# A change to a kernel

A Trainium2 kernel in Tile. Each change is traced through the code before it is run; then its result is given, and at the end why.

## The inputs

From the reference program:

~~~python
D_MODEL = 1024
BATCH = 1
SEQ = 2048
DEPTH = 1
CTX_LEN = 256
GRID_W = 64
RET_HEADS = 4
RET_DK = 128
RET_DV = 128
RET_CHUNK = 128
RET_W = RET_HEADS * RET_DV
RET_SCALE = RET_DK ** -0.5
ATT_HEADS = 8
ATT_KV_HEADS = 2
ATT_GROUP = ATT_HEADS // ATT_KV_HEADS
ATT_HD = 64
ATT_W = ATT_HEADS * ATT_HD
ATT_SCALE = ATT_HD ** -0.5
Q_BLOCK = 128
MIX_W = RET_W + ATT_W
D_FF = 4 * D_MODEL
ROPE_BASE = 10000.0
EPS = 1e-6
RQ_OFF = 0
RK_OFF = RQ_OFF + RET_HEADS * RET_DK
RV_OFF = RK_OFF + RET_HEADS * RET_DK
RG_OFF = RV_OFF + RET_W
AQ_OFF = RG_OFF + RET_W
AK_OFF = AQ_OFF + ATT_W
AV_OFF = AK_OFF + ATT_KV_HEADS * ATT_HD
D_IN = AV_OFF + ATT_KV_HEADS * ATT_HD
SPLIT_IDX = [RK_OFF, RV_OFF, RG_OFF, AQ_OFF, AK_OFF, AV_OFF]
kernel_name = "hybrid_retention_gqa_dit_layer"
_drawn_inputs = setup_inputs
def setup_inputs(seed: int = 0) -> dict:
    key = jax.random.key(seed)
    ks = jax.random.split(key, 17)
    f32 = jnp.float32
    nrm = lambda k, shape, s: jax.random.normal(k, shape, f32) * s
    base_rate = -(5.0 + jnp.arange(RET_HEADS, dtype=f32)) * np.float32(np.log(2.0))
    return {
        "x": nrm(ks[0], (BATCH, SEQ, D_MODEL), 1.0),
        "c": nrm(ks[1], (BATCH, D_MODEL), 1.0),
        "ctx": nrm(ks[2], (BATCH, CTX_LEN, D_MODEL), 1.0),
        "c_ctx": nrm(ks[3], (D_MODEL,), 1.0),
        "w_mod": nrm(ks[4], (DEPTH, D_MODEL, 6 * D_MODEL), 0.01),
        "b_mod": nrm(ks[5], (DEPTH, 6 * D_MODEL), 0.02),
        "norm1_g": 1.0 + nrm(ks[6], (DEPTH, D_MODEL), 0.02),
        "norm2_g": 1.0 + nrm(ks[7], (DEPTH, D_MODEL), 0.02),
        "w_in": nrm(ks[8], (DEPTH, D_MODEL, D_IN), D_MODEL ** -0.5),
        "w_out": nrm(ks[9], (DEPTH, MIX_W, D_MODEL), MIX_W ** -0.5),
        "ret_log_rate": base_rate[None, None, :] + nrm(ks[10], (DEPTH, 2, RET_HEADS), 0.05),
        "ret_gn_g": 1.0 + nrm(ks[11], (DEPTH, RET_W), 0.02),
        "q_norm_g": 1.0 + nrm(ks[12], (DEPTH, ATT_HD), 0.02),
        "k_norm_g": 1.0 + nrm(ks[13], (DEPTH, ATT_HD), 0.02),
        "w_ff1": nrm(ks[14], (DEPTH, D_MODEL, D_FF), D_MODEL ** -0.5),
        "w_ff2": nrm(ks[15], (DEPTH, D_FF, D_MODEL), D_FF ** -0.5),
        "final_norm_g": 1.0 + nrm(ks[16], (D_MODEL,), 0.02),
    }
def setup_inputs(seed=0):
    import zlib
    import numpy as np
    out = dict(_drawn_inputs(seed))
    spreads = {}
    factors = {'ctx': 4.538,
     'c_ctx': 7.475,
     'norm1_g': 8.0,
     'norm2_g': 8.0,
     'ret_gn_g': 8.0,
     'q_norm_g': 8.0,
     'k_norm_g': 8.0,
     'final_norm_g': 2.86}
    for name, (base, spread) in spreads.items():
        noise = np.random.default_rng([zlib.crc32(name.encode()), seed]).standard_normal(out[name].shape)
        drawn = base * np.exp(spread * noise) if base else spread * noise
        out[name] = jnp.asarray(drawn.astype(out[name].dtype))
    for name, factor in factors.items():
        out[name] = (out[name] * factor).astype(out[name].dtype)
    return out
~~~

## The kernel

This version passes the check below. Parts that the changes do not touch are left out, as marked.

~~~python
import math
from contextlib import ExitStack
import numpy as np
import concourse.bass as bass
import concourse.tile as tile
from concourse import mybir
from concourse._compat import with_exitstack
from concourse.masks import make_identity
F32 = mybir.dt.float32
F32R = mybir.dt.float32r
F16 = mybir.dt.float16
BF16 = mybir.dt.bfloat16
# ... lines 13 to 15 left out
AX = mybir.AxisListType
PSUM = bass.MemoryType.PSUM
DRAM = bass.MemoryType.DRAM
P = 128
D = 1024
KT = D // P
SEQ = 2048
CTX = 256
NT = SEQ // P
# ... lines 25 to 28 left out
HD = 64
DFF = 4096
EPS = 1e-6
# ... lines 32 to 36 left out
C_RQ, C_RK, C_RV, C_RG, C_AQ, C_AKV = 0, 512, 1024, 1536, 2048, 2560
# ... lines 38 to 42 left out
def layer_kernel(ctx: ExitStack, tc: tile.TileContext, a: dict, out: bass.AP):
    nc = tc.nc
    mm = nc.tensor.matmul
    const = ctx.enter_context(tc.tile_pool(name="const", bufs=1, reuse_waits="tile"))
# ... lines 47 to 49 left out
    def split(hi, lo, src, eng=None):
        nc.scalar.activation(hi, src, AF.Copy)
        (eng or nc.vector).tensor_tensor(lo, src, f32(hi), op=ALU.subtract)
    def split16(hi, lo, src, eng=None):
        nc.scalar.activation(hi, src, AF.Copy)
        (eng or nc.vector).tensor_tensor(lo, src, hi, op=ALU.subtract)
    half = const.tile([P, 8], F32, name="half")
    nc.gpsimd.memset(half, -0.5)
    def rsqrt(pool, src, n, scale, tag):
        v, y = (pool.tile([P, 8], F32, name=f"r{x}_{tag}", tag=f"r{x}")[:, :n] for x in "vy")
        nc.gpsimd.tensor_scalar(v, src, scale, EPS, op0=ALU.mult, op1=ALU.add)
        nc.gpsimd.tensor_tensor(y, v, half[:, :n], op=ALU.pow)
        return y
    def scratch(name, n, shape, dtype=F32):
        return [dram.tile(shape, dtype, name=f"{name}{i}", tag=f"{name}{i}") for i in range(n)]
    rk_d = scratch("rk", NK, [P, 512])
    rv_d = scratch("rv", NK, [P, 512])
    rg_d = scratch("rg", NT, [P, 512])
    aq_d = scratch("aq", NT, [P, 2, 4, P], F16)
    qt_d = scratch("qt", NT, [P, 512])
    kt_d = scratch("kt", NT, [P, 512])
    av_d = dram.tile([P, 2, NK, HD], F32, name="av", tag="av")
    sf_d = scratch("sf", NT, [P, 512])
    vm_d = dram.tile([P], F32, name="vm", tag="vm")
    sm_d = dram.tile([P, 6], F32, name="smd", tag="smd")
# ... lines 75 to 81 stand in the diff
    s1 = const.tile([P, 2, KT], F32, name="s1")
    a2 = const.tile([P, KT], F32, name="a2")
    s2 = const.tile([P, KT], F32, name="s2")
# ... lines 85 to 91 stand in the diff
        nc.vector.tensor_scalar_max(x, x, 1e-15)
        nc.vector.tensor_single_scalar(x.bitcast(I32), x.bitcast(I32), 0x7F800000, op=ALU.bitwise_and)
    keep = ctx.enter_context(ExitStack())
    kp = keep.enter_context(tc.tile_pool(name="kp", bufs=1, reuse_waits="tile"))
    ks = kp.tile([P, 2, NK * P], F16, name="ks")
    wv = kp.tile([P, 2, NK, VW + 1], F16, name="wv")
# ... lines 98 to 101 left out
    class Group:
        def __init__(self, n, t, g):
            self.n, self.t, self.g = n, t, g
            self.p, self.hi, self.lo, self.s, self.m = {}, {}, {}, {}, {}
        def load(self, pool=None, tag="qr", bufs=4):
            self.qr = (pool or qp).tile([P, 2, 4, P], F16, name="qr", tag=tag, bufs=bufs)
# ... lines 108 to 124 left out
        def maximum(self, i):
            h, r = i // 9, i % 9
            m = self.m.pop(i)
            if r < 8:
                src, dst = m, self.nm[:, h, r // 4, r % 4 : r % 4 + 1]
            else:
                src, dst = m.rearrange("p (e k) -> p e k", e=2), self.nm[:, h, :, 4]
# ... lines 132 to 137 left out
        def turn(self):
# ... lines 139 to 143 left out
        def rows2(self):
            lo = self.qr[96:, 1]
# ... lines 146 to 156 left out
        def cast(self, j):
            hi = self.hi[j] = pp.tile([P, 2, 512], F16, name="phi", tag="phi")
            nc.scalar.activation(hi, self.p[j], AF.Copy)
        def low(self, j, i=None):
            if i in (None, 0):
                self.lo[j] = pp.tile([P, 2, 512], F16, name="plo", tag="plo")
            lo, p, hi = self.lo[j], self.p[j], self.hi[j]
# ... lines 164 to 167 left out
        def values(self, j):
# ... lines 169 to 172 left out
            hi, lo = self.hi.pop(j), self.lo.pop(j)
# ... lines 174 to 188 left out
        def combine(self, ats):
            if self.g == 0:
                ats[self.t] = room_tile("ma")
            at = ats[self.t][:, 4 * HD * self.g : 4 * HD * (self.g + 1)]
# ... lines 193 to 197 left out
    with ExitStack() as st:
        xp = st.enter_context(tc.tile_pool(name="xp", bufs=4, reuse_waits="tile"))
        tp = st.enter_context(tc.tile_pool(name="tp", bufs=2, reuse_waits="tile"))
        hp = st.enter_context(tc.tile_pool(name="hp", bufs=6, reuse_waits="tile"))
        wp = st.enter_context(tc.tile_pool(name="wp", bufs=6, reuse_waits="tile"))
        sg = st.enter_context(tc.tile_pool(name="sg", bufs=3, reuse_waits="tile"))
        op = st.enter_context(tc.tile_pool(name="op", bufs=2, reuse_waits="tile"))
        sm = st.enter_context(tc.tile_pool(name="sm", bufs=3, reuse_waits="tile"))
        one = st.enter_context(tc.tile_pool(name="one", bufs=1, reuse_waits="tile"))
        psM = st.enter_context(tc.tile_pool(name="psM", bufs=1, space=PSUM, reuse_waits="tile"))
        psT = st.enter_context(tc.tile_pool(name="psT", bufs=2, space=PSUM, reuse_waits="tile"))
        psO = st.enter_context(tc.tile_pool(name="psO", bufs=5, space=PSUM, reuse_waits="tile"))
# ... lines 210 to 226 left out
            def __init__(self, q, b):
                self.q, self.w = q, {}
                self.b = b[:, q % 2 * self.W : (q % 2 + 1) * self.W]
# ... lines 230 to 267 left out
            def add(i, k):
                w = x.pop((i, k))
                if k == 0:
                    x["acc"] = one.tile([P, 512], F32, name="macc", tag="mb")
                for r in range(2):
                    c, acc = cc[:, k + r, :1], x["acc"]
                    if k + r == 0:
                        nc.vector.tensor_scalar_mul(acc, w[:, r], c)
                    else:
                        nc.vector.scalar_tensor_tensor(acc, w[:, r], c, acc, op0=ALU.mult, op1=ALU.add)
                if (i, k) != (1, KT - 2):
                    load(*((i, k + 2) if k + 2 < KT else (1, 0)))
# ... lines 280 to 282 left out
                    x["ps"] = psM.tile([P, 512], F32, name="mps", tag="mps")
# ... lines 284 to 314 left out
            ss = sm.tile([P, k], F32, name="ss", tag=f"ss{k}", bufs=2)
# ... lines 316 to 319 left out
                junk = tp.tile([P, D], BF16, name="junk", tag="junk", bufs=1)
# ... lines 321 to 356 left out
            hi = wp.tile([P, 2, 512], F32R, name="whi", tag="whi")
            lo = wp.tile([P, 2, 512], F32R, name="wlo", tag="wlo")
# ... lines 359 to 362 left out
        g2 = one.tile([P, 2, 2, HD], F32, name="g2")
# ... lines 364 to 380 left out
            t1 = op.tile([P, 512], F32, name="t1", tag="t1")
            t2 = op.tile([P, 512], F32, name="t2", tag="t2")
# ... lines 383 to 409 left out
        later = []
        def post(col, kind, i, ps):
# ... lines 412 to 419 left out
                y = op.tile([P, 512], F32, name="ys", tag="ys")
# ... lines 421 to 446 left out
                y = op.tile([P, 512], F32, name="ys", tag="ys")
# ... lines 448 to 457 left out
                y = op.tile([P, 512], F32, name="ys", tag="ys")
# ... lines 459 to 472 left out
            else:
# ... lines 474 to 489 left out
                def turn(kn=kn):
# ... lines 491 to 495 left out
        def value_parts():
# ... lines 497 to 513 left out
            def scale():
# ... lines 515 to 539 left out
        def ff_scales():
            x = {}
            def spread():
                w = xp.tile([P, D], F32, name="fs", tag="x", bufs=6)
# ... lines 544 to 558 left out
            def scales():
                b = x["b"] = sm.tile([P, 16], F32, name="fsb", tag="fsb", bufs=1)
                nc.vector.tensor_reduce(
                    b[:, 10:16], x["m"].rearrange("p (q a) -> p a q", a=6), axis=AX.X, op=ALU.max
                )
                nc.vector.tensor_copy(b[:, :4], b[:, 10:14])
                w1, w2, ma, ms, h, c = (b[:, i : i + 1] for i in range(6))
                nc.vector.scalar_tensor_tensor(h, ma, 32.0, ms, op0=ALU.mult, op1=ALU.add)
                nc.vector.tensor_scalar_mul(h, h, 1.001)
                nc.vector.tensor_tensor(c, ma, ms, op=ALU.add)
                nc.vector.scalar_tensor_tensor(c, w1, 1025.0, c, op0=ALU.mult, op1=ALU.mult)
                for v in (w1, w2, h, c):
                    binade(v)
                nc.vector.reciprocal(b[:, 6:7], h)
                nc.vector.tensor_scalar_mul(b[:, 6:7], b[:, 6:7], 4096.0)
                for v in (a2, s2):
                    nc.vector.tensor_scalar_mul(v, v, b[:, 6:7])
                nc.vector.reciprocal(sc1, w1)
                nc.vector.tensor_scalar_mul(sc1, sc1, 4096.0)
                nc.vector.reciprocal(b[:, 7:8], c)
# ... lines 579 to 593 stand in the diff
                nc.vector.tensor_reduce(m, g, axis=AX.X, op=ALU.max, apply_absolute_value=True)
                for v in (w, y, m):
                    binade(v)
                nc.vector.tensor_scalar_mul(y, y, 2.0**-10)
                nc.vector.tensor_tensor(gns[:, 0:1], y, y, op=ALU.mult)
# ... lines 599 to 602 left out
                nc.vector.reciprocal(t, sco)
                for i, v in enumerate((y, inv)):
                    h = xp.tile([P, D], F32, name="fh", tag="x", bufs=6)
                    nc.vector.tensor_scalar(h, g, t, v, op0=ALU.mult, op1=ALU.mult)
                    nc.sync.dma_start(g1_d[i].unsqueeze(0), h[:1])
            return [spread, scales, output_scales]
        def decay_tables():
            x = {}
            def load():
                x["rel"] = xp.tile([P, 4, P], F32, name="rel", tag="x", bufs=6)
                nc.sync.dma_start(x["rel"], a["rel"])
                w = x["w"] = xp.tile([P, D], F32, name="dw", tag="x", bufs=6)
                nc.sync.dma_start(w[:, :8], a["ret_log_rate"][0].rearrange("a b -> (a b)").partition_broadcast(P))
                nc.sync.dma_start(w[:, 8:10], a["pos"])
            def rates():
                w = x["w"]
                lr, u, w1, ln, z, zz, lg, big = (w[:, 8 * i : 8 * i + 8] for i in (0, 2, 3, 4, 5, 6, 7, 8))
# ... lines 620 to 648 left out
            def rest():
# ... lines 650 to 667 left out
        def products(ps, h, w, width, ks):
            hi, lo = h
            for k in ks:
                wh, wl = (x[:, k % 2, :width] for x in w[k // 2])
# ... lines 672 to 674 left out
        def start():
# ... lines 676 to 678 left out
            pairs = [load_x(G[i : i + 2]) for i in range(0, len(G), 2)]
            hs, w, begun, raw = new_h(G), [], {}, []
# ... lines 681 to 720 left out
        hs, w, begun = start()
# ... lines 722 to 779 left out
        for fn in later:
            fn()
    attn = ctx.enter_context(ExitStack())
    side = ctx.enter_context(ExitStack())
    def pool(stack, name, bufs=1, **kw):
        return stack.enter_context(tc.tile_pool(name=name, bufs=bufs, reuse_waits="tile", **kw))
# ... lines 786 to 791 left out
    sm = pool(side, "sm2", 3, side="right")
    xp = pool(side, "wx", 2, side="right")
    banks = ctx.enter_context(ExitStack())
# ... lines 795 to 810 left out
    def bank(i, shape=(P, 4, P)):
        return psX.tile(list(shape), F32, name=f"bank{i}", tag=f"bank{i}")
    events = {}
    def on(k, phase, fn, *args):
        events.setdefault((k, phase), []).append((fn, args))
    def run(k, phase):
        for fn, args in events.pop((k, phase), ()):
# ... lines 818 to 823 left out
        while what not in settled:
            link()
    def rsqrt_chain(src, n, scale, tag, chain=chain, eps=EPS):
        v, y = (sm.tile([P, n], F32, name=f"c{x}_{tag}", tag=f"c{x}_{tag}") for x in "vy")
        chain.append(lambda: nc.gpsimd.tensor_scalar(v, src, scale, eps, op0=ALU.mult, op1=ALU.add))
        chain.append(lambda: nc.gpsimd.tensor_tensor(y, v, half[:, :n], op=ALU.pow))
        return y
# ... lines 831 to 868 left out
    def room_tile(tag, dtype=F32, shape=(P, 512)):
        return rp.tile(list(shape), dtype, name=tag, tag=tag, bufs=BUFS.get(tag, 1))
# ... lines 871 to 911 left out
            nc.vector.tensor_tensor(new("at", c), x.pop(("ps", c)), dT, op=ALU.mult)
# ... lines 913 to 944 left out
            nc.gpsimd.tensor_tensor(o, o, x["gate", c], op=ALU.mult)
# ... lines 946 to 988 left out
    rest = []
    def rest_steps(n):
        for _ in range(min(n, len(rest))):
            fn, *args = rest.pop(0)
            fn(*args)
# ... lines 994 to 998 left out
        def fetch(k, n):
            w = xp.tile([P, 2, 512], F32, name="wos", tag="xr", bufs=3)
            src = a["w_out"][0, k * P : (k + 2) * P, n * 512 : (n + 1) * 512]
            nc.sync.dma_start(w, src.rearrange("(k p) n -> p k n", p=P))
            w_[k, n], w_[k + 1, n] = w[:, 0], w[:, 1]
        def gate(k, n):
            g = w_["g", k // 4][:, n * 512 : (n + 1) * 512]
            nc.gpsimd.tensor_tensor(w_[k, n], w_[k, n], g, op=ALU.mult)
        def part(k, n, i):
            c = slice(n * 512, (n + 1) * 512)
            if i == 0:
                nc.scalar.activation(wo[:, k, 0, c], w_[k, n], AF.Copy)
            else:
                nc.vector.tensor_tensor(wo[:, k, 1, c], w_[k, n], wo[:, k, 0, c], op=ALU.subtract)
# ... lines 1013 to 1023 left out
    def output_tile(t, k, last):
# ... lines 1025 to 1032 left out
                nc.tensor.transpose(y["ps"][:, q], src[:, q * P : (q + 1) * P], ident)
        def part(w, i):
            y[w, i] = room_tile(w + "hl"[i], F16, (P, 4, P))
            if i == 0:
                nc.scalar.activation(y[w, 0], y["ps"], AF.Copy)
            else:
                nc.vector.tensor_tensor(y[w, 1], y["ps"], y[w, 0], op=ALU.subtract)
        def product(n, k):
# ... lines 1041 to 1043 left out
            hi, lo = y[w, 0][:, k % 4], y[w, 1][:, k % 4]
            wh, wl = (wo[:, k, i, n * 512 : (n + 1) * 512] for i in range(2))
# ... lines 1046 to 1048 left out
        def add(n):
            c = slice(n * 512, (n + 1) * 512)
            xc = y["x"][:, c]
            nc.vector.scalar_tensor_tensor(xc, y["acc", n], sco, xc, op0=ALU.mult, op1=ALU.add)
        def square(n):
            if n == 0:
                y["ss"] = sm.tile([P, 2], F32, name="ss", tag="ss")
            c = slice(n * 512, (n + 1) * 512)
            junk = xp.tile([P, 512], F32, name="junk", tag="u")
            nc.scalar.activation(junk, y["x"][:, c], AF.Square, accum_out=y["ss"][:, n : n + 1])
        def store_x():
            nc.sync.dma_start(x1_d[t], y["x"])
        def root():
            ss = y["ss"]
# ... lines 1063 to 1071 left out
                nc.tensor.transpose(y["ps"][:, i], y["x"][:, (4 * q + i) * P : (4 * q + i + 1) * P], ident)
# ... lines 1073 to 1075 left out
            nc.vector.tensor_tensor(u, y["ps"], bc(a2[:, s].unsqueeze(2), [P, 4, P]), op=ALU.mult)
# ... lines 1077 to 1092 left out
        for j, at in enumerate(places):
# ... lines 1094 to 1096 left out
        made = k + places[15] + 1
# ... lines 1098 to 1100 left out
        on(made + 1, "late", root)
        on(made + 4, "late", norm)
        if last:
            for q in range(2):
                rest.extend([(f, q) for f in (transpose_x, modulate, shift_, store_h)])
            return made, made + 5
        for q in range(2):
            at = k + (31 if t == 1 else 27) + q
            on(at, "pe", transpose_x, q)
            on(at + 1, "early", modulate, q)
            on(at + 1, "late", shift_, q)
            on(at + 2, "dma", store_h, q)
        return made, at + 3
    halves = [list(range(NT - 1, NT // 2 - 1, -1)), list(range(NT // 2 - 1, -1, -1))]
    def h_pair(hf, j):
        x = {}
        def fetch(g):
            w = xp.tile([P, KT, P], F32, name="hb", tag="hb", bufs=2)
            nc.sync.dma_start(w, h2_d[halves[hf][j + 4 * g]])
            x[f"b1{g + 1}"], x[f"b2{g + 1}"] = w[:, :4], w[:, 4:]
        def add(to, p, q, at=None):
# ... lines 1122 to 1141 stand in the diff
    done = attention()
    retention(24)
    output_weights(44)
    for n, t in enumerate(range(NT - 1, -1, -1)):
        made_at, last = output_tile(t, R0 + 43 + RF * n, n == NT - 1)
        if t in halves[0][4:]:
# ... lines 1148 to 1342 stand in the diff
                run(k, phase)
# ... lines 1344 to 1437 stand in the diff
    def freqs(n):
        return (np.float32(10000.0) ** (-np.arange(n, dtype=f) / f(n))).astype(f)
    ang = (t[:, None] * freqs(64)).astype(f)
    c, s = np.cos(ang).astype(f), np.sin(ang).astype(f)
    ret = np.stack([np.concatenate([c, c], 1), np.concatenate([-s, s], 1)], 1)
    row = np.repeat(np.arange(SEQ // 64, dtype=f), 64)
    col = np.tile(np.arange(64, dtype=f), SEQ // 64)
# ... lines 1445 to 1482 left out
~~~

## The check

Each version is built for the chip and then run in the instruction-level simulator with its race detector on. The run must end, and the outputs must be finite and agree with the reference within bounds. A version can fail by a data race, a semaphore race, a deadlock, NaN or inf, wrong values, a read of memory that it has not written, or a refusal by the build. The simulator fills memory that was never written with NaN and refuses most reads of bytes that still belong to an earlier tile. Tile gives a tile its slot at its first write; tiles of one tag take their slots in the order in which the code first writes them, while other ready work may be reordered; a deadlock over slots is found when the kernel is built.

## Change 1, to the kernel above

~~~diff
--- before.py
+++ after.py
@@ -75,7 +75,9 @@
     g1_d = [dram.tile([D], F32, name=f"g1d{i}", tag=f"g1d{i}") for i in range(2)]
     h2_d = scratch("h2", NT, [P, KT, P])
     x1_d = scratch("x1", NT, [P, D])
-    hf_d = [scratch(f"hf{i}", 7, [P, 2, 4, 512], F16) for i in range(2)]
+    hf_d = scratch("hf", 7, [P, 2, 4, 512], F16)
+    u_d = [scratch(f"u{i}", 2, [4, P, 4, 4, P]) for i in range(4)]
+    wf_d = [scratch(f"wf{i}", 7, [P, 4, 2, 512], F16) for i in range(4)]
     gs_d = dram.tile([D], F32, name="gs", tag="gs")
     gate_d = [dram.tile([D], F32, name=f"gate{r}", tag=f"gate{r}") for r in range(2)]
     a1 = const.tile([P, 2, KT], F32, name="a1")
@@ -85,7 +87,7 @@
     wmx = const.tile([P, 88], F32, name="wmx")
     sc1 = const.tile([P, 1], F32, name="sc1")
     scu = const.tile([P, 1], F32, name="scu")
-    sc2 = const.tile([P, 1], F32, name="sc2")
+    scw = const.tile([P, 1], F32, name="scw")
     gns = const.tile([P, 2], F32, name="gns")
     sco = const.tile([P, 1], F32, name="sco")
     def binade(x):
@@ -579,15 +581,13 @@
                 nc.vector.tensor_scalar_mul(b[:, 7:8], b[:, 7:8], 64.0)
                 nc.vector.tensor_tensor(scu, h, w1, op=ALU.mult)
                 nc.vector.scalar_tensor_tensor(scu, scu, 2.0**-24, b[:, 7:8], op0=ALU.mult, op1=ALU.mult)
-                g, m = x["g", 1], b[:, 8:9]
-                nc.vector.tensor_reduce(m, g, axis=AX.X, op=ALU.max, apply_absolute_value=True)
-                binade(m)
-                nc.vector.scalar_tensor_tensor(w2, m, 2.0, w2, op0=ALU.mult, op1=ALU.mult)
-                nc.vector.reciprocal(m, w2)
-                nc.vector.tensor_scalar(g, g, m, 8192.0, op0=ALU.mult, op1=ALU.mult)
+                nc.vector.reciprocal(scw, w2)
+                nc.vector.tensor_scalar_mul(scw, scw, 4096.0)
+                g, t = x["g", 1], b[:, 8:9]
+                nc.vector.tensor_tensor(t, c, c, op=ALU.mult)
+                nc.vector.tensor_scalar_mul(t, t, 2.0**-24)
+                nc.vector.tensor_scalar(g, g, t, w2, op0=ALU.mult, op1=ALU.mult)
                 nc.sync.dma_start(gs_d.unsqueeze(0), g[:1])
-                nc.vector.tensor_tensor(sc2, c, c, op=ALU.mult)
-                nc.vector.scalar_tensor_tensor(sc2, sc2, 2.0**-25, w2, op0=ALU.mult, op1=ALU.mult)
             def output_scales():
                 b, g = x["b"], x["g", 0]
                 w, y, m, t = (b[:, i : i + 1] for i in (14, 15, 8, 9))
@@ -1122,20 +1122,24 @@
             x[to] = x[at] if at else xp.tile([P, 4, P], F32, name="hs", tag="hu", bufs=3)
             nc.gpsimd.tensor_tensor(x[to], x[p], x[q], op=ALU.subtract)
         def form(i, w):
+            if hf == 1:
+                f = hs[1, i][:, :, :, j * P : (j + 1) * P]
+                split16(f[:, 0], f[:, 1], x[w], nc.gpsimd if i % 2 else nc.vector)
+                return
             f = xp.tile([P, 2, 4, P], F16, name="hp", tag="hp", bufs=2)
             split16(f[:, 0], f[:, 1], x[w], nc.gpsimd)
             x["made"] = i, f
         def store():
             if "made" in x:
                 i, f = x.pop("made")
-                nc.sync.dma_start(hf_d[hf][i][:, :, :, j * P : (j + 1) * P], f)
+                nc.sync.dma_start(hf_d[i][:, :, :, j * P : (j + 1) * P], f)
         steps = [(fetch, 0), (fetch, 1), (add, "t1", "b12", "b11"), (form, 0, "b11"), (add, "t2", "b22", "t1")]
         steps += [(form, 5, "t1"), (add, "t3", "b22", "b12", "b12"), (form, 1, "t2"), (add, "t4", "b21", "t2", "t1")]
         steps += [(form, 3, "b21"), (form, 2, "t3"), (form, 6, "b22"), (form, 4, "t4")]
         def step(fn, *at):
             store()
             fn(*at)
-        return [lambda at=at: step(*at) for at in steps] + [store]
+        return [lambda at=at: step(*at) for at in steps] + [store] * (hf == 0)
     for i in range(3):
         on(18 + i, "begin", more_keys, 0, i)
         on(26 + 4 * i, "late", more_keys, 1, i)
@@ -1148,195 +1152,353 @@
             for i, step in enumerate(h_pair(0, 11 - t)):
                 on(last + (2 + i if i < 2 else 4 + 2 * i), "dma" if i < 2 else "late", step)
     FB = 256
-    NF = FB // P
     NB = DFF // FB
-    NM = NT // 2
+    AHEAD = 6
+    ITEMS = [(b, (0,)) for b in range(AHEAD)] + [(b, (0, 1)) for b in range(AHEAD, NB)]
+    ITEMS += [(b, (1,)) for b in range(AHEAD)]
+    PLACE = {b % NB: ((b - AHEAD) // 4, (b - AHEAD) % 4) for b in range(AHEAD, AHEAD + NB)}
     ff = {}
     early_ff = ctx.enter_context(ExitStack())
     late_ff = ctx.enter_context(ExitStack())
+    class Ring:
+        def __init__(self, *slots):
+            self.slots, self.n = [], 0
+            for slot in slots:
+                self.extend(*slot)
+        def extend(self, pool, tag, n):
+            self.slots += [(pool, tag, n)] * n
+            self.n = 0
+        def tile(self, shape, dtype, name):
+            pool, tag, n = self.slots[self.n % len(self.slots)]
+            self.n += 1
+            return pool.tile(list(shape), dtype, name=name, tag=tag, bufs=n)
+    hs = {}
     def open_early():
         attn.close()
         keep.close()
-        ff["h"] = pool(early_ff, "fh", 7)
-        ff["w1"] = pool(early_ff, "fw", 7)
-        ff["r"] = pool(early_ff, "fr")
-        ff["ps1"] = pool(early_ff, "fp1", 4, space=PSUM)
+        ff["h"] = [pool(early_ff, "fh0", 7)]
+        ff["w"] = Ring((pool(early_ff, "fw"), "w", 7))
+        ff["r"] = Ring((pool(early_ff, "fr"), "r", 6))
+        ff["ps"] = Ring((pool(early_ff, "fp1", space=PSUM), "p", 4))
     def open_late():
         room.close()
-        ff["w2"] = pool(late_ff, "fw2", 4, side="right")
-        ff["s"] = pool(late_ff, "fs", 4, side="right")
-        ff["up"] = pool(late_ff, "fq", 6, side="right")
-        ff["a"] = pool(late_ff, "fa", 8, side="right")
-        ff["x"] = pool(late_ff, "fx", 1, side="right")
+        ff["h"].append(pool(late_ff, "fh1", 7, side="right"))
+        ff["w"].extend(pool(late_ff, "fw2", side="right"), "w", 3)
+        ff["r"].extend(pool(late_ff, "fr2", side="right"), "r", 5)
+        ff["ps"].extend(pool(late_ff, "fp2", space=PSUM), "p", 2)
         ff["sm"] = pool(late_ff, "fsm", 2, side="right")
-        ff["ps2"] = [pool(late_ff, "fp2", 2, space=PSUM)]
         one = pool(late_ff, "f1", 1, side="right")
         ff["g2"] = one.tile([P, D], F32, name="g2b")
         nc.sync.dma_start(ff["g2"], gs_d.partition_broadcast(P))
         ff["fg"] = one.tile([P, D], F32, name="fgb")
         nc.sync.dma_start(ff["fg"], a["final_norm_g"].partition_broadcast(P))
-    raw1, w1, w2, hs = {}, {}, {}, {}
-    def fetch_w1(b):
-        f0 = b % NB * FB
+        for i in range(7):
+            hs[1, i] = ff["h"][1].tile([P, 2, 4, 512], F16, name="hf", tag="hf")
+    raw1, w1 = {}, {}
+    def fetch_w1(n):
+        if n >= len(ITEMS):
+            return
+        f0 = ITEMS[n][0] * FB
         for i in range(2):
             w = xp.tile([P, D], F32, name="w1r", tag="xr", bufs=3).rearrange("p (k n) -> p k n", k=4)
             src = a["w_ff1"][0, i * 512 : (i + 1) * 512, f0 : f0 + FB]
             nc.sync.dma_start(w, src.rearrange("(k p) n -> p k n", p=P))
             for j in range(2):
-                raw1[b, f"a{j + 1}{i + 1}"] = w[:, :, j * P : (j + 1) * P]
-    def sum_w1(b, to, x, y, op):
-        s = raw1[b, to] = xp.tile([P, 4, P], F32, name="w1s", tag="w1s", bufs=4)
-        nc.gpsimd.tensor_tensor(s, raw1[b, x], raw1[b, y], op=op)
+                raw1[n, f"a{j + 1}{i + 1}"] = w[:, :, j * P : (j + 1) * P]
+    def sum_w1(n, to, x, y, op):
+        if n < len(ITEMS):
+            s = raw1[n, to] = xp.tile([P, 4, P], F32, name="w1s", tag="w1s", bufs=4)
+            nc.gpsimd.tensor_tensor(s, raw1[n, x], raw1[n, y], op=op)
     SUMS1 = [("s1", "a21", "a22", ALU.add), ("s2", "s1", "a11", ALU.subtract)]
     SUMS1 += [("s3", "a11", "a21", ALU.subtract), ("s4", "a12", "s2", ALU.subtract)]
     FORMS1 = ["a11", "s2", "s3", "a12", "a22", "s1", "s4"]
-    def form_w1(b, i):
-        w = w1[b, i] = ff["w1"].tile([P, 2, 4, P], F16, name="w1f", tag="w1f")
-        src = raw1[b, FORMS1[i]]
-        nc.scalar.activation(w[:, 0], src, AF.Copy, scale=sc1)
-        nc.vector.scalar_tensor_tensor(w[:, 1], src, sc1, w[:, 0], op0=ALU.mult, op1=ALU.subtract)
-    queue2 = [(b, i, n) for b in range(2 * NB) for i in range(NF) for n in range(2)]
-    fetched, made = [], []
-    first2 = {}
-    def fetch_first():
-        for i in range(NF):
-            first2[i] = xp.tile([P, D], F32, name="w2r", tag="hb", bufs=2)
-            nc.sync.dma_start(first2[i], a["w_ff2"][0, i * P : (i + 1) * P, :])
-        for n in range(2):
-            first2["g", n] = xp.tile([P, 512], F32, name="g2h", tag="hu", bufs=3)
-            nc.sync.dma_start(first2["g", n], gs_d[n * 512 : (n + 1) * 512].partition_broadcast(P))
-    def gate_first(i, n):
-        w = first2[i][:, n * 512 : (n + 1) * 512]
-        nc.gpsimd.tensor_tensor(w, w, first2["g", n], op=ALU.mult)
-    def fetch_w2():
-        if len(fetched) < 2 * NF:
-            fetched.append(None)
-        elif len(fetched) < len(queue2):
-            b, i, n = queue2[len(fetched)]
-            f0 = b % NB * FB
-            w = ff["s"].tile([P, 512], F32, name="ws", tag="ws")
-            c = slice(n * 512, (n + 1) * 512)
-            nc.sync.dma_start(w, a["w_ff2"][0, f0 + i * P : f0 + (i + 1) * P, c])
-            fetched.append(w)
-    def make_w2(ahead=2):
-        if len(made) == len(queue2):
-            return
-        while len(fetched) < min(len(made) + 1 + ahead, len(queue2)):
-            fetch_w2()
-        b, i, n = queue2[len(made)]
-        c = slice(n * 512, (n + 1) * 512)
-        w = fetched[len(made)] if b else first2[i][:, c]
-        made.append(None)
-        if n == 0:
-            w2[b, i] = [ff["w2"].tile([P, D], F16, name=f"w2{x}", tag=f"w2{x}") for x in ("hi", "lo")]
-        hi, lo = w2[b, i]
-        if b:
-            nc.gpsimd.tensor_tensor(w, w, ff["g2"][:, c], op=ALU.mult)
-        split16(hi[:, c], lo[:, c], w)
-    def fetch_h(hf, i):
-        h = hs[i] = ff["h"].tile([P, 2, 4, 512], F16, name="hf", tag="hf")
-        nc.sync.dma_start(h, hf_d[hf][i])
-    us, pu = {}, {}
-    accs = []
-    def up_part(b, i, k):
+    def form_w1(n, i):
+        if n < len(ITEMS):
+            w = w1[n, i] = ff["w"].tile([P, 2, 4, P], F16, "w1f")
+            src = raw1.pop((n, FORMS1[i])) if i > 2 else raw1[n, FORMS1[i]]
+            nc.scalar.activation(w[:, 0], src, AF.Copy, scale=sc1)
+            nc.vector.scalar_tensor_tensor(w[:, 1], src, sc1, w[:, 0], op0=ALU.mult, op1=ALU.subtract)
+    def fetch_h(i):
+        h = hs[0, i] = ff["h"][0].tile([P, 2, 4, 512], F16, name="hf", tag="hf")
+        nc.sync.dma_start(h, hf_d[i])
+    pu = {}
+    stores = []
+    def up_part(n, i, hf, k):
         if k == 0:
-            pu[i] = ff["ps1"].tile([P, 512], F32, name="pu", tag="pu")
-        whi, wlo = (w1[b, i][:, x, k] for x in range(2))
-        hi, lo = (hs[i][:, x, k] for x in range(2))
-        mm(pu[i], whi, hi, start=k == 0, stop=False)
-        mm(pu[i], whi, lo, start=False, stop=False)
-        mm(pu[i], wlo, hi, start=False, stop=k == 3)
-    def new_r(name):
-        return ff["r"].tile([P, 512], F32, name=name, tag="v" if name == "v" else "r", bufs=1 if name == "v" else 5)
-    rs = {}
-    def relu(f, tg):
-        r = rs[f, tg]
-        nc.scalar.activation(r, r, AF.Relu, scale=scu)
-        nc.gpsimd.tensor_tensor(r, r, r, op=ALU.mult)
-    def up_split(f, tg):
-        us[f, tg] = [ff["up"].tile([P, 512], F16, name=f"u{x}", tag=f"u{x}") for x in ("hi", "lo")]
-        split16(*us[f, tg], rs.pop((f, tg)))
-    def up_out(i):
-        ps = pu.pop(i)
+            pu[hf, i] = ff["ps"].tile([P, 512], F32, "pu")
+        whi, wlo = (w1[n, i][:, x, k] for x in range(2))
+        hi, lo = (hs[hf, i][:, x, k] for x in range(2))
+        mm(pu[hf, i], whi, hi, start=k == 0, stop=False)
+        mm(pu[hf, i], whi, lo, start=False, stop=False)
+        mm(pu[hf, i], wlo, hi, start=False, stop=k == 3)
+    def up_out(n, i, hf):
+        ps = pu.pop((hf, i))
+        def new_r():
+            return ff["r"].tile([P, 512], F32, "r")
         def add(to, x):
             nc.vector.tensor_tensor(to, ps, x, op=ALU.add)
             return to
+        def done(r, f, tg):
+            nc.scalar.activation(r, r, AF.Relu, scale=scu)
+            nc.gpsimd.tensor_tensor(r, r, r, op=ALU.mult)
+            stores.append((ITEMS[n][0], hf, 2 * tg + f, r))
         if i == 0:
-            pu["v"] = new_r("v")
-            nc.scalar.activation(pu["v"], ps, AF.Copy)
+            pu[hf, "v"] = new_r()
+            nc.scalar.activation(pu[hf, "v"], ps, AF.Copy)
         elif i == 1:
-            pu["q"] = add(new_r("q"), pu["v"])
+            pu[hf, "q"] = add(new_r(), pu[hf, "v"])
         elif i == 2:
-            rs[1, 0] = add(new_r("w"), pu["q"])
+            pu[hf, "w"] = add(new_r(), pu[hf, "q"])
         elif i == 3:
-            rs[0, 0] = add(new_r("r"), pu["v"])
-            relu(0, 0)
+            done(add(new_r(), pu[hf, "v"]), 0, 0)
         elif i == 4:
-            pu["w"] = rs[1, 0]
-            rs[1, 0] = add(new_r("r"), pu["w"])
-            relu(1, 0)
+            done(add(new_r(), pu[hf, "w"]), 1, 0)
         elif i == 5:
-            rs[1, 1] = add(pu["w"], pu["w"])
-            relu(1, 1)
-            add(pu["q"], pu["q"])
+            done(add(pu[hf, "w"], pu[hf, "w"]), 1, 1)
+            add(pu[hf, "q"], pu[hf, "q"])
         elif i == 6:
-            rs[0, 1] = add(pu["q"], pu["q"])
-            relu(0, 1)
-    SPLIT_AFTER = {4: (0, 0), 5: (1, 0), 7: (1, 1), 10: (0, 1)}
-    FORMS_AT = [(0, 0), (1, 0), (3, 0), (5, 0)]
-    def down(b, m, n, acc):
-        c = slice(n * 512, (n + 1) * 512)
-        ps = ff["ps2"][(2 * m + n) // 2 % len(ff["ps2"])].tile([P, 512], F32, name="pd", tag="pd")
-        for f in range(NF):
-            uh, ul = (x[:, m % 4 * P : (m % 4 + 1) * P] for x in us[b, f, m // 4])
-            wh, wl = (x[:, c] for x in w2[b, f])
-            mm(ps, uh, wh, start=f == 0, stop=False)
-            mm(ps, uh, wl, start=False, stop=False)
-            mm(ps, ul, wh, start=False, stop=f == NF - 1)
-        nc.vector.scalar_tensor_tensor(acc[:, c], ps, sc2, acc[:, c], op0=ALU.mult, op1=ALU.add)
-    def load_acc(t):
-        acc = ff["a"].tile([P, D], F32, name="acc", tag="acc")
-        nc.sync.dma_start(acc, x1_d[t])
-        return acc
-    def square(acc, ss):
-        junk = ff["x"].tile([P, D], BF16, name="junk", tag="junk")
-        nc.scalar.activation(junk[:, : acc.shape[1]], acc, AF.Square, accum_out=ss)
-    def finish(t, acc, r, spread=False, c=slice(0, D)):
-        def whole():
-            nc.vector.scalar_tensor_tensor(acc[:, c], acc[:, c], r, ff["fg"][:, c], op0=ALU.mult, op1=ALU.mult)
-        def part():
-            nc.scalar.activation(acc[:, c], acc[:, c], AF.Copy, scale=r)
-            nc.gpsimd.tensor_tensor(acc[:, c], acc[:, c], ff["fg"][:, c], op=ALU.mult)
+            done(add(pu[hf, "q"], pu[hf, "q"]), 0, 1)
+    def store_u():
+        b, hf, blk, r = stores.pop(0)
+        rd, slot = PLACE[b]
+        dst = u_d[rd][hf][:, :, blk, slot].rearrange("q p t -> p q t")
+        nc.sync.dma_start(dst, r.rearrange("p (q t) -> p q t", q=4))
+    def w2_steps(b):
+        x = {}
+        rd, slot = PLACE[b]
+        def fetch(f):
+            w = xp.tile([P, D], F32, name="w2r", tag="hb", bufs=2)
+            nc.sync.dma_start(w, a["w_ff2"][0, b * FB + f * P : b * FB + (f + 1) * P, :])
+            x[f"b{f + 1}1"], x[f"b{f + 1}2"] = w[:, :512], w[:, 512:]
+        def add(to, p, q, at=None):
+            x[to] = x[at] if at else xp.tile([P, 512], F32, name="w2s", tag="hu", bufs=3)
+            nc.gpsimd.tensor_tensor(x[to], x[p], x[q], op=ALU.subtract)
+        def form(i, w):
+            f = xp.tile([P, 2, 512], F16, name="w2f", tag="hp", bufs=2)
+            nc.scalar.activation(f[:, 0], x[w], AF.Copy, scale=scw)
+            nc.vector.scalar_tensor_tensor(f[:, 1], x[w], scw, f[:, 0], op0=ALU.mult, op1=ALU.subtract)
+            x["made"] = i, f
         def store():
-            nc.sync.dma_start(out[0, t * P : (t + 1) * P, c], acc[:, c])
-        return [part if spread else whole, store]
+            if "made" in x:
+                i, f = x.pop("made")
+                nc.sync.dma_start(wf_d[rd][i][:, slot], f)
+        steps = [(add, "t1", "b12", "b11"), (form, 0, "b11"), (add, "t2", "b22", "t1")]
+        steps += [(form, 5, "t1"), (add, "t3", "b22", "b12", "b12"), (form, 2, "t2"), (add, "t4", "b21", "t2", "t1")]
+        steps += [(form, 1, "b21"), (form, 3, "t3"), (form, 6, "b22"), (form, 4, "t4")]
+        def step(fn, *at):
+            store()
+            fn(*at)
+        return [lambda f=f: fetch(f) for f in range(2)] + [lambda at=at: step(*at) for at in steps] + [store]
     def prelude(k0):
         on(k0 - 8, "dma", fetch_w1, 0)
         on(k0 - 2, "late", sum_w1, 0, *SUMS1[0])
         on(k0 - 1, "late", sum_w1, 0, *SUMS1[1])
         on(k0, "begin", open_early)
         for i in range(7):
-            on(k0 + i // 2, "dma", fetch_h, 0, i)
+            on(k0 + i // 2, "dma", fetch_h, i)
             on(k0 + 2 + 2 * i, "late", form_w1, 0, i)
         on(k0, "late", sum_w1, 0, *SUMS1[2])
         on(k0 + 3, "late", sum_w1, 0, *SUMS1[3])
         on(k0 + 16, "dma", fetch_w1, 1)
-        on(k0 + 18, "dma", fetch_first)
-        for i in range(NF):
-            for n in range(2):
-                on(k0 + 27 + 2 * i + n, "late", gate_first, i, n)
         for i in range(4):
             for k in range(4):
-                on(k0 + 14 + 4 * i + k, "pe", up_part, 0, i, k)
-            on(k0 + 17 + 4 * i, "late", up_out, i)
-            on(k0 + 24 + 2 * i, "late", sum_w1, 1, *SUMS1[i])
-    def up_split_of(b, f, tg):
-        up_split(f, tg)
-        us[b, f, tg] = us.pop((f, tg))
+                on(k0 + 14 + 4 * i + k, "pe", up_part, 0, i, 0, k)
+            on(k0 + 17 + 4 * i, "late", up_out, 0, i, 0)
+            on(k0 + 20 + 2 * i, "late", sum_w1, 1, *SUMS1[i])
+            on(k0 + 22 + 3 * i, "late", form_w1, 1, i)
     on(made_at + 1, "begin", open_late)
     prelude(done)
     PHASES = ("begin", "scores", "piece", "maximum", "early", "exp", "cast", "low", "chain", "pe", "values")
     PHASES += ("late", "dma")
+    def up_jobs():
+        pairs = [step for j in range(4) for step in h_pair(1, j)]
+        later = [step for b in PLACE for step in w2_steps(b)]
+        owed = 0.0
+        for n, (b, halves_) in enumerate(ITEMS):
+            both = len(halves_) == 2
+            if 1 in halves_:
+                rest_steps(len(rest))
+                while pairs:
+                    pairs.pop(0)()
+            last0 = max(m for m, (_, h) in enumerate(ITEMS) if 0 in h)
+            for i in range(4 if n == 0 else 0, 7):
+                for hf in halves_:
+                    for k in range(4):
+                        up_part(n, i, hf, k)
+                    if len(stores) > 1:
+                        store_u()
+                    if hf == halves_[-1]:
+                        if n > 0 and i < 4:
+                            sum_w1(n + 1, *SUMS1[i])
+                        if n > 0 or i > 3:
+                            form_w1(n + 1, i)
+                        if i == 4:
+                            fetch_w1(n + 2)
+                    up_out(n, i, hf)
+                    if rest:
+                        rest_steps(2)
+                    elif pairs:
+                        pairs.pop(0)()
+                        if pairs and i % 2:
+                            pairs.pop(0)()
+                    elif later and n > AHEAD - 1:
+                        owed += 1.25
+                        while later and owed >= 1:
+                            owed -= 1
+                            later.pop(0)()
+                    if n == last0 + 1:
+                        fetch_w2(0, i)
+                    if n == len(ITEMS) - 1:
+                        prepare(0, i - 1)
+            if n == len(ITEMS) - 2:
+                for blk in RAW:
+                    fetch_u(0, blk)
+                fetch_y(0)
+        while later:
+            later.pop(0)()
+        while stores:
+            store_u()
+        prepare(0, 6)
+    PAIRS = [(rd, hf, q) for rd in range(4) for hf in range(2) for q in range(4)]
+    RAW = (2, 3, 0, 1)
+    NAMES = ("a11", "a12", "a21", "a22")
+    FORMS2 = ("a11", "a12", "s2", "s3", "a22", "s1", "s4")
+    w2, uf, raw2, ys = {}, {}, {}, {}
+    rings = {}
+    def fetch_w2(rd, i):
+        w = w2[rd, i] = ff["h"][rd % 2].tile([P, 4, 2, 512], F16, name="w2", tag="hf")
+        nc.sync.dma_start(w, wf_d[rd][i])
+    def fetch_u(p, blk):
+        if p < len(PAIRS):
+            rd, hf, q = PAIRS[p]
+            if "raw" not in rings:
+                rings["raw"] = Ring((xp, "w1s", 4), (xp, "hu", 3))
+                rings["sum"] = Ring((xp, "hp", 2), (xp, "u", 2))
+                rings["y"] = Ring((xp, "xr", 3), (xp, "hb", 2))
+            w = raw2[p, NAMES[blk]] = rings["raw"].tile([P, 4, P], F32, "ur")
+            nc.sync.dma_start(w, u_d[rd][hf][q, :, blk])
+    def tiles_of(p):
+        _, hf, q = PAIRS[p]
+        return halves[hf][q], halves[hf][q + 4]
+    def fetch_y(p):
+        if p < len(PAIRS):
+            for g, t in enumerate(tiles_of(p)):
+                y = ys[p, g] = rings["y"].tile([P, D], F32, "y")
+                nc.sync.dma_start(y, x1_d[t])
+    def sum_u(p, to, x, y, op, at=None):
+        s = raw2[p, to] = raw2[p, at] if at else rings["sum"].tile([P, 4, P], F32, "us")
+        nc.gpsimd.tensor_tensor(s, raw2[p, x], raw2[p, y], op=op)
+    def prepare(p, i):
+        if p >= len(PAIRS) or i < 0:
+            return
+        if i == 0:
+            sum_u(p, "s1", "a21", "a22", ALU.add)
+            sum_u(p, "s2", "s1", "a11", ALU.subtract)
+        if i == 1:
+            sum_u(p, "s3", "a11", "a21", ALU.subtract, "a21")
+        if i == 3:
+            sum_u(p, "s4", "a12", "s2", ALU.subtract, "s2")
+        u = uf[p, i] = ff["w"].tile([P, 2, 4, P], F16, "uf")
+        split16(u[:, 0], u[:, 1], raw2[p, FORMS2[i]])
+    def down(p, i):
+        rd = PAIRS[p][0]
+        ps = pu[i] = ff["ps"].tile([P, 512], F32, "pd")
+        u, w = uf.pop((p, i)), w2[rd, i]
+        for b in range(4):
+            mm(ps, u[:, 0, b], w[:, b, 0], start=b == 0, stop=False)
+            mm(ps, u[:, 0, b], w[:, b, 1], start=False, stop=False)
+            mm(ps, u[:, 1, b], w[:, b, 0], start=False, stop=b == 3)
+    xs_ = {}
+    gates = []
+    def down_out(p, i):
+        ps = pu.pop(i)
+        def add(x, to=None):
+            to = to if to is not None else ff["r"].tile([P, 512], F32, "d")
+            nc.vector.tensor_tensor(to, ps, xs_[x], op=ALU.add)
+            return to
+        if i == 0:
+            xs_["x"] = ff["r"].tile([P, 512], F32, "d")
+            nc.scalar.activation(xs_["x"], ps, AF.Copy)
+        elif i == 1:
+            gates.append((p, 0, 0, add("x")))
+        elif i == 2:
+            xs_["u2"] = add("x")
+        elif i == 3:
+            xs_["u3"] = add("u2")
+        elif i == 4:
+            gates.append((p, 1, 0, add("u3")))
+        elif i == 5:
+            gates.append((p, 1, 1, add("u3", xs_["u3"])))
+            add("u2", xs_["u2"])
+        elif i == 6:
+            gates.append((p, 0, 1, add("u2", xs_["u2"])))
+    sums = {}
+    def gate(fast=False):
+        p, g, n, c = gates.pop(0)
+        s = slice(n * 512, (n + 1) * 512)
+        y = ys[p, g][:, s]
+        eng = nc.vector if fast else nc.gpsimd
+        eng.tensor_tensor(c, c, ff["g2"][:, s], op=ALU.mult)
+        eng.tensor_tensor(y, y, c, op=ALU.add)
+        if PAIRS[p][0] < 3:
+            if (g, n) in ((1, 1), (0, 1)):
+                written.append((p, g))
+            return
+        if n == 0:
+            sums[p, g] = ff["sm"].tile([P, 2], F32, name="ss", tag=f"ss{g}")
+        junk = xp.tile([P, 512], F32, name="junk", tag="u", bufs=2)
+        nc.scalar.activation(junk, y, AF.Square, accum_out=sums[p, g][:, n : n + 1])
+        if n == 1:
+            ending(p, g)
+    written = []
+    def write():
+        p, g = written.pop(0)
+        nc.sync.dma_start(x1_d[tiles_of(p)[g]], ys.pop((p, g)))
+    def ending(p, g):
+        ss, y, t = sums.pop((p, g)), ys.pop((p, g)), tiles_of(p)[g]
+        rest.append((lambda: nc.vector.tensor_tensor(ss[:, :1], ss[:, :1], ss[:, 1:], op=ALU.add),))
+        steps = []
+        r = rsqrt_chain(ss[:, :1], 1, 1.0 / D, "e", steps)
+        rest.extend((step,) for step in steps)
+        def whole(c):
+            nc.vector.scalar_tensor_tensor(y[:, c], y[:, c], r, ff["fg"][:, c], op0=ALU.mult, op1=ALU.mult)
+        def store(c):
+            nc.sync.dma_start(out[0, t * P : (t + 1) * P, c], y[:, c])
+        if p == len(PAIRS) - 1:
+            for i in range(2):
+                c = slice(i * 512, (i + 1) * 512)
+                rest.extend([(whole, c), (store, c)])
+        else:
+            c = slice(0, D)
+            rest.extend([(whole, c), (lambda: None,), (store, c)])
+    def down_jobs():
+        for i in range(7):
+            fetch_w2(1, i)
+        for blk in RAW:
+            fetch_u(1, blk)
+        for p, (rd, hf, q) in enumerate(PAIRS):
+            final = p == len(PAIRS) - 1
+            for i in range(7):
+                down(p, i)
+                prepare(p + 1, i)
+                if i in (2, 3, 4, 5):
+                    fetch_u(p + 2, RAW[i - 2])
+                if i == 3:
+                    fetch_y(p + 1)
+                rest_steps(2)
+                while gates and not final:
+                    gate()
+                down_out(p, i)
+                if final:
+                    while gates:
+                        gate(i > 4)
+                if written and i in (1, 2):
+                    write()
+                if (hf, q) == (1, 3) and rd in (0, 1):
+                    fetch_w2(rd + 2, i)
+        while gates:
+            gate(True)
+        rest_steps(len(rest))
     with tc.manual_schedule():
         for k in range(min(events)[0], max(made_at + 1, last) + 1):
             for phase in PHASES:
@@ -1344,94 +1506,8 @@
                 if phase in ("maximum", "low", "late"):
                     link()
         assert not events and not chain
-        def roots(ss, ms):
-            steps = []
-            r = rsqrt_chain(ss[:, ms[0] : ms[-1] + 1], len(ms), 1.0 / D, f"e{len(ms)}", steps)
-            rest.extend((step,) for step in steps)
-            return {m: r[:, i : i + 1] for i, m in enumerate(ms)}
-        def ending(ss, ms):
-            r = roots(ss, ms)
-            def fetch(m):
-                accs[m] = load_acc(halves[1][m])
-            for m in ms:
-                rest.extend((step,) for step in finish(halves[0][m], accs[m], r[m]))
-            rest.extend((lambda: None,) for _ in range(4))
-            rest.extend((fetch, m) for m in ms)
-        def last_ending(ss, m):
-            if m == NM - 1:
-                nc.vector.tensor_tensor(ss[:, m : m + 1], ss[:, m : m + 1], ss[:, m + 1 :], op=ALU.add)
-            ms = {2: range(3), 4: (3, 4), 6: (5, 6), 7: (7,)}[m]
-            r = roots(ss, ms)
-            how = [(i, i == 4, slice(0, D)) for i in ms]
-            c = [slice(i * D // 2, (i + 1) * D // 2) for i in range(2)]
-            if m >= NM - 2:
-                how = [*how[:-1], (m, m < NM - 1, c[0]), (m, False, c[1])]
-            steps = [finish(halves[1][i], accs[i], r[i], spread, c) for i, spread, c in how]
-            rest.extend((step,) for steps in zip(*steps) for step in steps)
-        pairs = [step for j in range(4) for step in h_pair(1, j)]
-        LATE = (6, 7)
-        for i in range(4 * NF):
-            fetch_w2()
-        for b in range(2 * NB):
-            turn, final = b == NB - 1, b == 2 * NB - 1
-            if turn or final:
-                ss = ff["sm"].tile([P, NM + 1], F32, name="ss", tag="ss")
-            jobs = [("up", i) for i in range(7) if b or i > 3]
-            if b:
-                jobs += [("down", b - 1, m, n) for m in LATE for n in range(2)]
-            jobs += [("down", b, m, n) for m in range(NM) for n in range(2) if final or m not in LATE]
-            for i, (what, *at) in enumerate(jobs, 0 if b else 4):
-                if what == "up":
-                    for k in range(4):
-                        up_part(b, i, k)
-                    if b < 2 * NB - 1:
-                        if i < 4:
-                            sum_w1(b + 1, *SUMS1[i])
-                        if i < 3 or b == 0:
-                            form_w1(b + 1, i if b else i - 4)
-                    up_out(i)
-                    if i in SPLIT_AFTER:
-                        up_split_of(b, *SPLIT_AFTER[i])
-                    if b == 0:
-                        accs.extend(load_acc(t) for t in halves[0][2 * i - 8 : 2 * i - 6])
-                        for _ in range(2 if i == 4 else 1):
-                            make_w2(0)
-                    if turn:
-                        fetch_h(1, i)
-                    rest_steps(len(rest) if final else 4 if b else (0, 2, 2)[i - 4])
-                    continue
-                bb, m, n = at
-                if b == 0 and i == 7:
-                    accs.extend(load_acc(t) for t in halves[0][6:])
-                down(bb, m, n, accs[m])
-                if i in SPLIT_AFTER:
-                    up_split_of(b, *SPLIT_AFTER[i])
-                if final and m == NM - 1 and bb == b:
-                    square(accs[m][:, n * 512 : (n + 1) * 512], ss[:, m + n : m + n + 1])
-                if b < 2 * NB - 1 and (m, n) in FORMS_AT and bb == b:
-                    form_w1(b + 1, FORMS_AT.index((m, n)) + 3)
-                if bb == b and (m, n) == (2, 0) and b < 2 * NB - 2:
-                    fetch_w1(b + 2)
-                rest_steps((6 if m <= 5 else 2) if final else 3 if b else 1)
-                if pairs and b and n == 0:
-                    pairs.pop(0)()
-                if n == 1 and (b == NB and bb < b or turn and bb == b):
-                    square(accs[m], ss[:, m : m + 1])
-                    if m % 2:
-                        ending(ss, (m - 1, m))
-                if n == 0 or bb < b:
-                    continue
-                if m in (1, 2, 3, 4):
-                    make_w2()
-                if final and m < NM - 1:
-                    square(accs[m], ss[:, m : m + 1])
-                if final and m in (2, 4, 6, 7):
-                    last_ending(ss, m)
-            if b == 0:
-                banks.close()
-                ff["ps2"].append(pool(late_ff, "fp3", 2, space=PSUM))
-        assert not pairs
-        rest_steps(len(rest))
+        up_jobs()
+        down_jobs()
 def _constants():
     f = np.float32
     t = np.arange(SEQ, dtype=f)
~~~

### Trace

**Step 1. The hunks in order.**
- DRAM: `hf_d` keeps half 0 only. `u_d` (4 rounds x 2 halves) and `wf_d` (4 x 7) are new.
- Constants: `sc2` becomes `scw`, [P, 1].
- `scales`: `scw`, and the down-product factor goes into `g`.
- `h_pair`: half 1 writes straight into `hs[1, i]`, and its trailing `store` is gone.
- Main hunk: `ITEMS`, `PLACE`, class `Ring`, pools `fh0`, `fw`, `fr`, `fp1`, `fh1`, `fw2`, `fr2`, `fp2`; new up path, `store_u`, `w2_steps`, `up_jobs`, and a Winograd down path with `down_jobs`.
- Last hunk: the old block loop and `banks.close()` go; `up_jobs()` and `down_jobs()` are called.

**Step 2. Scales.** `b[:, 7:8]` is 64/c, so squared u carries 4096/c². `scw` is 4096/w2. The product carries 2^24/(c² w2), and g is multiplied by `t` = c²·2^-24 and by `w2`. These cancel. A binade rounds down, so u² stays under 16384 and s1 or s4 under 32768 in size. w2 entries stay under 8192, and t4, made of four of them, under 32768. Both fit fp16. The two pointer scalars `t` and `w2` are both fp32, which the Vector engine requires to match.

**Step 3. Up algebra.** Products 0 to 6 are a11·b11, s2·t2, s3·t3, a12·b21, a22·t4, s1·t1, s4·b22. `up_out` forms v, q = v+P1, w = q+P2, then C11 = v+P3, C21 = w+P4, C22 = w+P5, C12 = q+P5+P6. With t4 = b21 - t2 all signs are plus. Blocks `2 * tg + f` match (0,0), (1,0), (1,1), (0,1).

**Step 4. Down algebra.** `FORMS2` is a11, a12, s2, s3, a22, s1, s4; the weight forms are b11, b21, t2, t3, t4, t1, b22. `NAMES[blk]` with blk = 2·tg+f gives a(tg+1)(f+1), as u transposed needs. Gates go to (0,0), (1,0), (1,1), (0,1). The algebra agrees with `down_out`.

**Step 5. Places.** `PLACE` maps b = 6..15 to rounds 0, 1 and the first half of 2, and b = 0..5 to (2,2) .. (3,3). All 16 slots are filled once, so `u_d` and `wf_d` are fully written. `while later` drains before the down loop starts.

**Step 6. Space and banks.** An `hf` tile is 2·4·512·2 = 8192 bytes, seven make 56 KiB. Late pools: old 16+8+12+32+2+8 = 78 KiB, new 56+6+10+8 = 80 KiB, besides small tiles. The early pools stay at 56+14+12. Growth is 2 KiB and the full total is in omitted lines. PSUM pools are 4+2, and the former pair `fp3` is not opened, so leaving `banks` open adds nothing.

**Step 7. The prelude's end.** `form_w1` for item 1 sits as late as k0+31, where the old last event was k0+30. The loop ends at `max(made_at + 1, last)`. The values of `done` and `made_at` rest on omitted lines, so this cannot be decided here.

**Step 8. How many `r` tiles are alive in a two-half item?** Items 6 to 15 carry `(0, 1)`. Allocation order is v0, v1, q0, q1, w0, w1, r3_0, r3_1, r4_0, r4_1, ten per item. `if len(stores) > 1: store_u()` runs before each `up_out`. Six visits at i = 0..2 push nothing, so the queue falls to exactly one. At i=3, hf=0 nothing pops and one is pushed, giving two; every later visit pops one and pushes one. An item therefore ends with [q0, q1]. The next item's i=0, hf=0 pops q0, and the old q1 stays until i=3, hf=1. At the w1 allocation (i=2, hf=1) the live tiles are old q1, v0, v1, q0, q1, w0, w1: seven. Eleven slots exist in all, which looks ample.

**Step 9. Does the ring hand them out from one pool?** No. `self.slots += [(pool, tag, n)] * n` gives six entries of `fr` followed by five of `fr2`, and `self.slots[self.n % len(self.slots)]` names the pool regardless of what is free. Indices 0..5 are `fr`, with only six slots.
`extend` sets `self.n = 0` at `open_late`. Let a be the number of prelude allocations made after it, from 0 to 4 (v, q, w, r). Item 0 in `up_jobs` adds one (i=4), and items 1 to 5 add 25. Item 6 + m starts at a + 26 + 10m.

**Step 10. First, middle and last trips, a = 0.**
- m=0: start 26, w1 at 31, index 9. The leftover comes from a one-half item: its q is at 22, index 0, in `fr`. Window 28..32 puts five tiles in `fr2`, which fits.
- m=1: start 36, w1 at 41, index 8. Window 39..41 plus old q1 at 29, index 7, makes four in `fr2`.
- m=4, item 10: start 66, index 0. v0, v1, q0, q1, w0, w1 are at indices 0..5, all `fr`. Old q1 is item 9's allocation 56+3 = 59, index 4, also `fr`.
- m=9: start 116, w0 at 120, index 10, another crowded `fr2` window of five plus an old q1 at 109, index 10.

At item 10, w1 thus asks `fr` for a seventh tile with six in use. Could one be free earlier? v0 is last read by `done(add(new_r(), pu[hf, "v"]), 0, 0)` at i=3, hf=0; v1 at i=3, hf=1. q0, q1 and w0 are reused through i=5 and i=6. Old q1 needs `store_u` at i=3, hf=1. In the written order all come after w1's first write, `add(new_r(), pu[hf, "q"])` at i=2, hf=1. That write and v0's last read are both Vector instructions, in this order under `manual_schedule`. v0's last read cannot go first.

**Step 11. Does another a escape?** w1's index is (a + 31 + 10m) mod 11 = (a + 9 - m) mod 11. It is 5 at m = a + 4, and a is 0 to 4, so m is 4 to 8, always inside 0..9, and the preceding item is two-half in each case. The count uses any free slot of the pool; a strict rotation would only collide sooner. So no alignment escapes this seventh tile in the count.

**Step 12. Other rings, briefly.** `w1s` uses four sums on four slots as before. In the final round `sums` order is n=0 then n=1 for both g. Half-1 `h` writes finish in `while pairs` before item 6 reads them. Nothing here precedes the slot cycle.

**Step 13. Weighing.** The arithmetic, scales and block indices close. The prelude limit stays open and depends on unseen values. The likely fault is the `r` ring: a seventh live tile sent to the six-slot pool `fr` in one of items 10 to 14, waiting on later instructions. The forecast is a slot deadlock reported when the kernel is built.

Verdict before the run: it deadlocks (chance of passing: 9 in 100).

### Result

The version deadlocked.

~~~text
DeadlockException: Deadlock detected!
Tile r_24944 (needed by I-24945, InstTensorTensor from kernel.py::1239) is waiting for a slot of tag 'r' (without tag= or offset=, a tile's tag is its name) of pool 'fr2' (bufs=5); all of that tag's slots are held by r_24612, r_24860, r_24883, r_24904, r_24926.
Tile pu_25071 (needed by I-25072, InstMatmult from kernel.py::1231) is waiting for a slot of tag 'p' of pool 'fp1' (bufs=4); all of that tag's slots are held by pu_24931, pu_24948, pu_24975, pu_24996.
If the tiles on a line above must be live at the same time, raise bufs= for their tag or give some of them another tag.
  line 1555, in kernel: with tile.TileContext(nc, schedule_with_timeline_sim=True) as tc:
~~~

## Trying a fix

Steps 9 and 10 found the blind ring; here `fr2` is short, a sixth tile against `bufs=5`. By spacing, r_24612 is likely old q1, the next four v0, v1, q0, q1, and r_24944 w0. Fixing pools by role cures it; similar slot clashes are mended too.

~~~diff
--- before.py
+++ after.py
@@ -1234,6 +1234,7 @@
     def up_out(n, i, hf):
         ps = pu.pop((hf, i))
-        def new_r():
-            return ff["r"].tile([P, 512], F32, "r")
+        def new_r(k=-1):
+            rpool, tag, bufs = ff["r"].slots[k]
+            return rpool.tile([P, 512], F32, name="r", tag=tag, bufs=bufs)
         def add(to, x):
             nc.vector.tensor_tensor(to, ps, x, op=ALU.add)
@@ -1247,7 +1248,7 @@
             nc.scalar.activation(pu[hf, "v"], ps, AF.Copy)
         elif i == 1:
-            pu[hf, "q"] = add(new_r(), pu[hf, "v"])
+            pu[hf, "q"] = add(new_r(0), pu[hf, "v"])
         elif i == 2:
-            pu[hf, "w"] = add(new_r(), pu[hf, "q"])
+            pu[hf, "w"] = add(new_r(0), pu[hf, "q"])
         elif i == 3:
             done(add(new_r(), pu[hf, "v"]), 0, 0)
@@ -1374,5 +1375,5 @@
             if "raw" not in rings:
                 rings["raw"] = Ring((xp, "w1s", 4), (xp, "hu", 3))
-                rings["sum"] = Ring((xp, "hp", 2), (xp, "u", 2))
+                rings["sum"] = Ring((xp, "u", 2), (xp, "hp", 2))
                 rings["y"] = Ring((xp, "xr", 3), (xp, "hb", 2))
             w = raw2[p, NAMES[blk]] = rings["raw"].tile([P, 4, P], F32, "ur")
@@ -1447,6 +1448,5 @@
         if n == 0:
             sums[p, g] = ff["sm"].tile([P, 2], F32, name="ss", tag=f"ss{g}")
-        junk = xp.tile([P, 512], F32, name="junk", tag="u", bufs=2)
-        nc.scalar.activation(junk, y, AF.Square, accum_out=sums[p, g][:, n : n + 1])
+        nc.scalar.activation(c, y, AF.Square, accum_out=sums[p, g][:, n : n + 1])
         if n == 1:
             ending(p, g)
@@ -1484,5 +1484,5 @@
                 if i in (2, 3, 4, 5):
                     fetch_u(p + 2, RAW[i - 2])
-                if i == 3:
+                if i == 6:
                     fetch_y(p + 1)
                 rest_steps(2)
~~~

With q and w in `fr`, five are live of six; v and the rest need three of five in `fr2`. Three hidden cycles close too: s1 and s2 held `hp` under pending forms, `junk` needed `u` while sums held it, and `fetch_y(28)` preceded the store of y(26, 0). No space is added. Values beyond the deadlock and left-out lines remain the risk. Chance of passing: 77 in 100.

The patched version passed the check.

The run confirms that the slot wait is gone and the values hold; the patched version was not run on a chip. The patch cures the fault for the check. The `Ring` order, `junk` and `fetch_y` hunks had no run alone, so the three hidden cycles rest on code reading. `fetch_y` gives up some lead: i == 3 becomes i == 6. Storing the old q1 before the new item fills the ring would be another place.

## Why change 1 failed

A tile waits for a slot of the pool that its call names; a free slot elsewhere does not help. The rule comes from the `pool` and `bufs` in the message, and from `self.slots[self.n % len(self.slots)]`, which ignores what is free. Before the change one pool `fr` served both tags, one slot for `v` and five for `r`, and an item had one half; no turn counter chose between pools for these tiles.

On a chip. The build stops while the instructions are being ordered, so no program exists and nothing reaches a chip.

The trace in hindsight. The forecast was right. Steps 8 and 9 decided it: the lingering q1 and a pool chosen by turn. Step 10 counts m=9 correctly as a "window of five plus an old q1", but does not conclude that turns 6 to 10 plus turn 10 again make six tiles for five slots, which is where this run deadlocked. Step 13 is false in "sent to the six-slot pool `fr` in one of items 10 to 14": the message names `fr2`. Step 12 never tests the shared `u` tag, which the patched version takes away from `junk`. Step 7 rested on left-out lines; its doubt is settled, since tracing got past `assert not events and not chain`.

To carry over. When a ring spreads tiles over several pools by a turn counter, count the live tiles per pool at every alignment, including those that a queued store still holds from the previous item, instead of comparing their number with the total of slots.
